# A change to a kernel

A Trainium2 kernel in Tile. Each change is traced through the code before it is run; then its result is given, and at the end why.

## The inputs

From the reference program:

~~~python
D_MODEL = 1024
BATCH = 1
SEQ = 1024
DEPTH = 1
PLE_DIM = 256
A_WIDTH = D_MODEL // 4
A_DK = 64
A_DV = 64
A_HEADS = A_WIDTH // A_DV
A_CHUNK = 16
B_WIDTH = D_MODEL // 4
B_CH = 64
B_GROUPS = B_WIDTH // B_CH
B_CHUNK = 128
C_WIDTH = D_MODEL // 2
C_NOPE = 64
C_ROPE = 32
C_V = 64
C_HEADS = C_WIDTH // C_V
C_Q_RANK = 384
C_KV_RANK = 256
Q_BLOCK = 128
ROPE_THETA = 10000.0
MIX_WIDTH = A_WIDTH + B_WIDTH + C_WIDTH
IN_SIZES = (A_WIDTH, A_WIDTH, A_WIDTH, A_WIDTH, B_WIDTH, B_WIDTH, C_Q_RANK, C_KV_RANK, C_ROPE)
IN_COLS = sum(IN_SIZES)
IN_SPLITS = tuple(int(s) for s in np.cumsum(IN_SIZES)[:-1])
D_FF = int(math.ceil(8 * D_MODEL / 3 / 256)) * 256
LN_EPS = 1e-5
RMS_EPS = 1e-6
DEEPNORM_ALPHA = (2 * DEPTH) ** 0.25
DEEPNORM_BETA = (8 * DEPTH) ** -0.25
kernel_name = "hybrid_hgrn2_sgu_mla_deepnorm"
_first_inputs = setup_inputs
_narrow_inputs = setup_inputs
~~~

The reference program's inputs, by name, type and shape:

~~~text
x: float32 [1, 1024, 1024]
p: float32 [1, 1, 1024, 256]
positions: int32 [1, 1024]
ln_in_g: float32 [1024]
ln_in_b: float32 [1024]
w_in: float32 [1, 1024, 2208]
hgrn_lb_logits: float32 [1, 256]
hgrn_norm_g: float32 [1, 256]
sgu_ln_g: float32 [1, 256]
sgu_ln_b: float32 [1, 256]
sgu_w_s: float32 [1, 4, 128, 128]
sgu_b_s: float32 [1, 4, 128]
mla_q_norm_g: float32 [1, 384]
mla_w_uq: float32 [1, 384, 768]
mla_kv_norm_g: float32 [1, 256]
mla_w_ukv: float32 [1, 256, 1024]
w_out: float32 [1, 1024, 1024]
ln1_g: float32 [1, 1024]
ln1_b: float32 [1, 1024]
w_gate_up: float32 [1, 1024, 5632]
w_down: float32 [1, 2816, 1024]
ple_w_gate: float32 [1, 1024, 1024]
ple_w_proj: float32 [1, 256, 1024]
ln2_g: float32 [1, 1024]
ln2_b: float32 [1, 1024]
~~~

## The kernel

This version passes the check below. Parts that the changes do not touch are left out, as marked.

~~~python
import math
from contextlib import ExitStack
import numpy as np
import concourse.bass as bass
import concourse.tile as tile
from concourse import mybir
F32 = mybir.dt.float32
F32R = mybir.dt.float32r
BF16 = mybir.dt.bfloat16
I32 = mybir.dt.int32
AF = mybir.ActivationFunctionType
ALU = mybir.AluOpType
AX = mybir.AxisListType
P = 128
S = 1024
D = 1024
NT = S // P
NK = D // P
FF = 2816
NF = FF // P
LN_EPS = 1e-5
RMS_EPS = 1e-6
ALPHA = 2.0 ** 0.25
QSCALE = 96.0 ** -0.5
NEG = -1e30
LEVELS = (1, 2, 4, 8, 16, 32, 64)
INV2PI = 1.0 / (2.0 * math.pi)
PIECES = []
# ... lines 29 to 36 left out
def build(tc, A, out):
    nc = tc.nc
    ctx = ExitStack()
    with ctx:
        cp = ctx.enter_context(tc.tile_pool(name="cp", bufs=1))
        wpool = ctx.enter_context(tc.tile_pool(name="wpool", bufs=1))
        xp = ctx.enter_context(tc.tile_pool(name="xp", bufs=1, reuse_waits="tile"))
        front = ExitStack()
        mp = front.enter_context(tc.tile_pool(name="mp", bufs=1, reuse_waits="tile"))
        pp = front.enter_context(tc.tile_pool(name="pp", bufs=1, space=bass.MemoryType.PSUM, reuse_waits="tile"))
        dp = ctx.enter_context(tc.tile_pool(name="dp", bufs=1, space=bass.MemoryType.DRAM))
        uid = [0]
        def nm(s):
            uid[0] += 1
            return f"{s}_{uid[0]}"
        def pg(shape=(P, 1024), dt=F32, n="pg"):
            return mp.tile(list(shape), dt, tag="pg", name=nm(n), bufs=8)
        def big(shape, dt=F32, n="big"):
            return mp.tile(list(shape), dt, tag="big", name=nm(n), bufs=4)
        def hslot(shape, dt=F32R, n="hs"):
            return mp.tile(list(shape), dt, tag="hs", name=nm(n), bufs=4)
        def smt(tag, bufs):
            def f(shape, dt=F32, n=tag):
                return mp.tile(list(shape), dt, tag=tag, name=nm(n), bufs=bufs)
            return f
# ... lines 62 to 64 left out
        def ld(shape, dt=F32, n="ld"):
            return xp.tile(list(shape), dt, tag="X", name=nm(n), bufs=2)
        def sm(shape, dt=F32, n="sm"):
            return xp.tile(list(shape), dt, tag="XM", name=nm(n), bufs=2)
        def ti(tag, w=8, bufs=4):
            return cp.tile([P, w], F32, tag="ti" + tag, name=nm("ti" + tag), bufs=bufs)
        def psu(n="u"):
            return pp.tile([P, 1024], F32, tag="u", name=nm(n), bufs=2)
        def psb(n="b"):
            return pp.tile([P, 512], F32, tag="b", name=nm(n), bufs=2)
        def psc(n="c"):
            return pp.tile([P, 512], F32, tag="c", name=nm(n), bufs=1)
        def psd(n="d"):
            return pp.tile([P, 512], F32, tag="d", name=nm(n), bufs=1)
        def dram(shape, n):
            return dp.tile(list(shape), F32, name=nm(n))
        mm = nc.tensor.matmul
        act = nc.scalar.activation
        V = nc.vector
        G = nc.gpsimd
        dma = nc.sync.dma_start
        sdma = nc.scalar.dma_start
        def sub_lo(eng, lo, src, hi):
            eng.tensor_tensor(out=lo, in0=src, in1=hi, op=ALU.subtract)
        npage = [0]
        def wpage(src, w=1024, gain=None, spot=None):
            raw = wpool.tile([P, 1024], F32, tag="raw", name=nm("raw"), bufs=3)
            dma(out=raw[:, :w], in_=src)
            pool, tag, bufs = spot or (wpool, "W", 10)
            hi = pool.tile([P, 1024], F32R, tag=tag, name=nm("whi"), bufs=bufs)
            lo = pool.tile([P, 1024], F32R, tag=tag, name=nm("wlo"), bufs=bufs)
            npage[0] += 1
            if gain is None:
                nc.scalar.copy(out=hi[:, :w], in_=raw[:, :w])
                sub_lo(G if npage[0] % 4 == 0 else V, lo[:, :w], raw[:, :w], hi[:, :w])
            else:
                act(out=hi[:, :w], in_=raw[:, :w], func=AF.Copy, scale=gain)
                V.scalar_tensor_tensor(out=lo[:, :w], in0=raw[:, :w], scalar=gain, in1=hi[:, :w],
                                       op0=ALU.mult, op1=ALU.subtract)
            return hi, lo
        def const(name, shape, dt=F32):
            t = cp.tile(list(shape), dt, name=nm(name))
            dma(out=t, in_=A[name])
            return t
        mhalf = cp.tile([P, 8], F32, name="mhalf")
        G.memset(mhalf, -0.5)
        def rstd_of(r, var, eps, mul=1.0):
            G.tensor_scalar(out=r, in0=var, scalar1=mul, scalar2=eps, op0=ALU.mult, op1=ALU.add)
            G.tensor_tensor(out=r, in0=r, in1=mhalf[:, :r.shape[1]], op=ALU.pow)
        def ln_stats(src, width, tag):
            k = width // min(width, 512)
            w = width // k
            st = cp.tile([P, k, 6], F32, tag="bn" + tag, name=nm("bnst"), bufs=1)
            for i in range(k):
                V.bn_stats(out=st[:, i, :], in_=src[:, i * w:(i + 1) * w])
            t = ti(tag)
            V.bn_aggr(out=t[:, 0:2], in_=st)
            rstd_of(t[:, 2:3], t[:, 1:2], LN_EPS)
            return t
        def ln_apply(dst, src, t, g, b, eng=None):
            if eng is not None:
                V.scalar_tensor_tensor(out=t[:, 3:4], in0=t[:, 0:1], scalar=-1.0, in1=t[:, 2:3],
                                       op0=ALU.mult, op1=ALU.mult)
                act(out=dst, in_=src, func=AF.Identity, scale=t[:, 2:3], bias=t[:, 3:4])
                V.tensor_tensor(out=dst, in0=dst, in1=g, op=ALU.mult)
                eng.tensor_tensor(out=dst, in0=dst, in1=b, op=ALU.add)
                return
            V.scalar_tensor_tensor(out=dst, in0=src, scalar=t[:, 0:1], in1=g, op0=ALU.subtract, op1=ALU.mult)
            V.scalar_tensor_tensor(out=dst, in0=dst, scalar=t[:, 2:3], in1=b, op0=ALU.mult, op1=ALU.add)
        def to_hT(src, t, hThi, hTlo):
            ps = psu("hT")
            for k in range(NK):
                nc.tensor.transpose(out=ps[:, k * P:(k + 1) * P], in_=src[:, k * P:(k + 1) * P], identity=ident)
            v = ps.rearrange("p (k n) -> p k n", k=NK)
            c = (t % 4) * P
            dh = hThi[t // 4][:, :, c:c + P]
            nc.scalar.copy(out=dh, in_=v)
            V.tensor_tensor(out=hTlo[t // 4][:, :, c:c + P], in0=v, in1=dh, op=ALU.subtract)
        def new_hT():
            hi = [hslot([P, NK, 512], n="hThi") for _ in range(2)]
            lo = [hslot([P, NK, 512], n="hTlo") for _ in range(2)]
            return hi, lo
# ... lines 147 to 158 left out
        def ple_pair(k):
            hl = big([P, 2, S], F32R, n="pT")
            for pairs, name, hi, lo, eng in ((pT, "pT", hl[:, 0, :], hl[:, 1, :], V),
                                             (wp, "w_pp", pg(dt=F32R, n="wph"), pg(dt=F32R, n="wpl"), G)):
                raw = wpool.tile([P, 1024], F32, tag="raw", name=nm("raw"), bufs=3)
                dma(out=raw, in_=A[name][k])
                nc.scalar.copy(out=hi, in_=raw)
                sub_lo(eng, lo, raw, hi)
                pairs.append((hi, lo))
        def x_load(t):
            xt = pg(n="x")
            dma(out=xt, in_=A["x"][t])
            return xt
# ... lines 172 to 180 left out
        def ple(t, hf):
            ps = (psc, psd)[hf]("ple")
            c = slice(hf * 512, hf * 512 + 512)
            tc_ = slice(t * P, (t + 1) * P)
            for k in range(2):
                mm(ps, pT[k][0][:, tc_], wp[k][0][:, c], start=(k == 0), stop=False)
                mm(ps, pT[k][0][:, tc_], wp[k][1][:, c], start=False, stop=False)
                mm(ps, pT[k][1][:, tc_], wp[k][0][:, c], start=False, stop=(k == 1))
            o = smH([P, 512], n="plo")
            nc.scalar.copy(out=o, in_=ps)
            dma(out=pl_d[t][:, c], in_=o)
        def w_in_T(i):
            return wpage(A["w_inT"][i])
        def nat_mm(ps, t, pages, width):
            n = 0
            for (hi, lo, ks) in pages:
                for j, k in enumerate(ks):
                    th = hThi[t // 4][:, k, (t % 4) * P:(t % 4 + 1) * P]
                    tl = hTlo[t // 4][:, k, (t % 4) * P:(t % 4 + 1) * P]
                    wh = hi[:, j * width:(j + 1) * width]
                    wl = lo[:, j * width:(j + 1) * width]
                    mm(ps, th, wh, start=(k == 0), stop=False)
                    mm(ps, th, wl, start=False, stop=False)
                    mm(ps, tl, wh, start=False, stop=(k == NK - 1))
        def nat_pages(name, width, per):
            pages = []
            k = 0
            i = 0
            while k < NK:
                ks = list(range(k, min(k + per, NK)))
                hi, lo = wpage(A[name][i][:, :len(ks) * width], len(ks) * width)
                pages.append((hi, lo, ks))
                k += per
                i += 1
            return pages
        def x_tile(t):
            xt = xts[t] if t < len(xts) else x_load(t)
            mv = ln_stats(xt, D, "l")
            ln_apply(xt, xt, mv, lnin[:, 0, :], lnin[:, 1, :], V)
            dma(out=h_d[t], in_=xt)
            to_hT(xt, t, hThi, hTlo)
        ai_pages = nat_pages("w_ai", 512, 2)
        norm_g = cp.tile([P, 256], F32, name="norm_g")
        dma(out=norm_g, in_=A["rows256"][0:1, 2, :].partition_broadcast(P))
        for t in range(NT):
# ... lines 226 to 231 left out
            nc.scalar.copy(out=vg[:, :256], in_=ps[:, :256])
            act(out=vg[:, 256:], in_=ps[:, 256:], func=AF.Silu)
            G.tensor_tensor(out=vg[:, 256:], in0=vg[:, 256:], in1=norm_g, op=ALU.mult)
            dma(out=v_d[t // 2][:, t % 2, :], in_=vg[:, :256])
# ... lines 236 to 238 left out
        cmask = cp.tile([P, P], BF16, name="cmask")
        V.tensor_copy(out=cmask, in_=cmaskf)
        identb = cp.tile([P, P], BF16, name="identb")
        V.tensor_copy(out=identb, in_=ident)
        lbt = cp.tile([P, 8], F32, name="lbt")
        dma(out=lbt[:, 0:2], in_=A["lbl"])
        V.tensor_tensor(out=lbt[:, 2:4], in0=lbt[:, 0:2], in1=lbt[:, 0:2], op=ALU.subtract)
        act(out=lbt[:, 2:4], in_=lbt[:, 2:4], func=AF.Exp)
        V.reciprocal(out=lbt[:, 4:6], in_=lbt[:, 2:4])
        V.tensor_tensor(out=lbt[:, 4:6], in0=lbt[:, 4:6], in1=lbt[:, 2:4], op=ALU.mult)
# ... lines 249 to 251 left out
        invf = cp.tile([P, 16], F32, name="invf")
        dma(out=invf, in_=A["invf"][0:1, :].partition_broadcast(P))
        posf = cp.tile([P, NT], F32, name="posf")
        V.tensor_copy(out=posf, in_=pos_i)
        NP_ = len(PIECES)
# ... lines 257 to 266 left out
        U = big([P, 2 * NP_, P], n="U")
# ... lines 268 to 286 left out
        t4 = t3[:, :, None, :].to_broadcast([P, NT, 4, 16])
        act(out=C4[:, :, :, 0:16], in_=c4, func=AF.Sin)
        act(out=C4[:, :, :, 16:32], in_=c4, func=AF.Sin)
        act(out=S4[:, :, :, 0:16], in_=t4, func=AF.Sin)
        act(out=S4[:, :, :, 16:32], in_=t4, func=AF.Sin, scale=-1.0)
        CS = []
        for nmx, src in (("C", C4), ("S", S4)):
            ps = psu("CS")
            for t in range(NT):
                nc.tensor.transpose(out=ps[:, t * P:(t + 1) * P],
# ... lines 297 to 300 left out
        CT, ST = CS
        def T_mm(pss, page):
            hi, lo = page
            for k in range(NK):
                wh = hi[:, k * P:(k + 1) * P]
                wl = lo[:, k * P:(k + 1) * P]
                for hf in range(2):
                    mm(pss[hf], wh, hThi[hf][:, k, :], start=(k == 0), stop=False)
                    mm(pss[hf], wh, hTlo[hf][:, k, :], start=False, stop=False)
                for hf in range(2):
                    mm(pss[hf], wl, hThi[hf][:, k, :], start=False, stop=(k == NK - 1))
        Fg, Kg, Qg = [], [], []
        for g in range(2):
            f = pg(n="f")
            kk = pg(n="k")
            pu = psu("af")
            pss = [pu[:, 0:512], pu[:, 512:1024]]
            T_mm(pss, w_in_T(g))
            for hf in range(2):
                c = slice(hf * 512, hf * 512 + 512)
                act(out=f[:, c], in_=pss[hf], func=AF.Sigmoid)
            V.tensor_scalar(out=f, in0=f, scalar1=lbt[:, 2 + g:3 + g], scalar2=lbt[:, 6 + g:7 + g],
                            op0=ALU.mult, op1=ALU.add)
# ... lines 324 to 326 left out
        for g in range(2):
            q = big([P, 2, S], n="q")
            G.memset(q[0:64, 1, :], 0.0)
            G.memset(q[64:128, 0, :], 0.0)
            pu = psu("aq")
            pss = [pu[:, 0:512], pu[:, 512:1024]]
            T_mm(pss, w_in_T(2 + g))
            for hf in range(2):
                c = slice(hf * 512, hf * 512 + 512)
                for hh in range(2):
                    r = slice(hh * 64, hh * 64 + 64)
                    act(out=q[r, hh, c], in_=pss[hf][r, :], func=AF.Silu)
            Qg.append(q)
        mski = sm([P, 64 * len(LEVELS)], I32, n="mski")
        dma(out=mski, in_=A["lmask"])
        masks = cp.tile([P, 64 * len(LEVELS)], mybir.dt.uint8, name="masks")
        V.tensor_copy(out=masks, in_=mski)
        Sc = [big([P, 4, 4, P], n="S") for _ in range(2)]
        for tp in range(4):
            ps = psu("dg")
            for tt in range(2):
                t = tp * 2 + tt
# ... lines 349 to 355 left out
        HF = S // 2
# ... lines 357 to 361 left out
        T = [[Fg[g][:, hf * HF:(hf + 1) * HF] for hf in range(2)] for g in range(2)]
        Tl = [pg(n="Tl") for _ in range(2)]
        Toff = 0
        for li, l in enumerate(LEVELS):
            nb = 64 // l
            n = HF // (2 * l)
            for hf in range(2):
                ps = psu("lv")
                for tt in range(4):
                    t = hf * 4 + tt
# ... lines 372 to 393 left out
        def put_mix(src, t, nt, k0, psf, smf):
            w = nt * 256
            ps = psf("mx")
            for j in range(2 * nt):
                nc.tensor.transpose(out=ps[:, j * P:(j + 1) * P], in_=src[:, j * P:(j + 1) * P], identity=ident)
            m = smf([P, 512], n="m")
            nc.scalar.copy(out=m[:, :w], in_=ps[:, :w])
            for j in range(nt):
                dma(out=mix_d[t // 4][t % 4 + j, :, k0:k0 + 2, :],
                    in_=m[:, j * 256:(j + 1) * 256].rearrange("p (k n) -> p k n", k=2))
        kvs = pg([P, NT, 2, 64], n="kvs")
        for tp in range(4):
            vv = ld([P, 2, 256], n="vk")
            dma(out=vv, in_=v_d[tp])
            pk = psc("kE")
            for tt in range(2):
                t = 2 * tp + tt
# ... lines 411 to 414 left out
            nc.scalar.copy(out=kE, in_=pk)
            pv = psc("kv")
            for tt in range(2):
                for g in range(2):
# ... lines 419 to 430 left out
        for t in range(NT):
            ps = psb("cq")
            nat_mm(ps[:, :384], t, q_pages, 384)
            cn = sm([P, 384], n="cn")
            ss = ti("c")
            act(out=cn, in_=ps[:, :384], func=AF.Square, accum_out=ss[:, 0:1])
            r = ss[:, 1:2]
            rstd_of(r, ss[:, 0:1], RMS_EPS, 1.0 / 384)
            act(out=cn, in_=ps[:, :384], func=AF.Copy, scale=r)
            dma(out=cn_d[t][:, 0:384], in_=cn)
        sgp = pg(n="sgp")
# ... lines 442 to 452 left out
        def hgrn_out(tp):
# ... lines 454 to 456 left out
            dma(out=gg, in_=g_d[tp])
            po = psc("ho")
            for tt in range(2):
                t = 2 * tp + tt
# ... lines 461 to 467 left out
            o = smH([P, 512], n="os")
            ss = ti("h", 16)
            for h in range(8):
                c = slice(h * 64, h * 64 + 64)
                act(out=o[:, c], in_=po[:, c], func=AF.Square, accum_out=ss[:, h:h + 1])
            r = ss[:, 8:16]
            rstd_of(r, ss[:, 0:8], RMS_EPS, 1.0 / 64)
            o3 = o.rearrange("p (h v) -> p h v", h=8)
            V.tensor_tensor(out=o3, in0=po.rearrange("p (h v) -> p h v", h=8), in1=r[:, :, None].to_broadcast([P, 8, 64]), op=ALU.mult)
            V.tensor_tensor(out=o, in0=o, in1=gg.rearrange("p t c -> p (t c)"), op=ALU.mult)
            put_mix(o, 2 * tp, 2, 0, psu, smH)
        def sgu(t):
            ps = psb("gb")
            nat_mm(ps, t, b_pages, 512)
            uv = smS([P, 512], n="uv")
            act(out=uv, in_=ps, func=AF.Gelu)
            mv = ln_stats(uv[:, 256:], 256, "g")
            ln_apply(uv[:, 256:], uv[:, 256:], mv, sgu_g, sgu_b)
            pz = psd("z")
            for c in range(4):
                mm(pz[:, c * 64:(c + 1) * 64], wsT[:, c, :], uv[:, 256 + c * 64:256 + (c + 1) * 64],
                   start=True, stop=True)
            for c in range(4):
                V.scalar_tensor_tensor(out=uv[:, c * 64:(c + 1) * 64], in0=pz[:, c * 64:(c + 1) * 64],
                                       scalar=bsT[:, c:c + 1], in1=uv[:, c * 64:(c + 1) * 64],
                                       op0=ALU.add, op1=ALU.mult)
            put_mix(uv, t, 1, 2, psd, smX)
        for tp in range(4):
            hgrn_out(tp)
# ... lines 497 to 499 left out
        for t in range(NT):
            ps = psb("ck")
            nat_mm(ps[:, :288], t, k_pages, 288)
            cn = sm([P, 288], n="cn")
            ss = ti("c")
            act(out=cn[:, :256], in_=ps[:, :256], func=AF.Square, accum_out=ss[:, 0:1])
            r = ss[:, 1:2]
            rstd_of(r, ss[:, 0:1], RMS_EPS, 1.0 / 256)
            act(out=cn[:, :256], in_=ps[:, :256], func=AF.Copy, scale=r)
            V.tensor_copy(out=cn[:, 256:288], in_=ps[:, 256:288])
            dma(out=cn_d[t][:, 384:672], in_=cn)
# ... lines 511 to 514 left out
        ckT = hslot([P, 2, 2, S], n="ckT")
        kraw = pg(n="kraw")
        perm = ld([P, P], n="perm")
        dma(out=perm, in_=A["perm"])
        for t in range(NT):
            cn = pg(n="cnl")
            dma(out=cn[:, :672], in_=cn_d[t])
            ps = psu("ct")
            for k in range(6):
                w = P if k < 5 else 32
                nc.tensor.transpose(out=ps[:w, k * P:(k + 1) * P], in_=cn[:, k * P:k * P + w], identity=ident)
            c = slice(t * P, (t + 1) * P)
# ... lines 527 to 532 left out
            for src, dh, dl in parts:
                nc.scalar.copy(out=dh, in_=src)
            nc.scalar.copy(out=kraw[:32, c], in_=ps[:32, 640:768])
            for src, dh, dl in parts:
                V.tensor_tensor(out=dl, in0=src, in1=dh, op=ALU.subtract)
        def cq_of(a, k, c):
            return cqT[k][:, a, c]
        def ck_of(a, k, c):
            return ckT[:, a, k, c]
        def lat_T(pss, pages, col, cT, nk):
            for k in range(nk):
                hi, lo = pages[k]
                wh, wl = hi[:, col:col + P], lo[:, col:col + P]
                for hf in range(2):
                    c = slice(hf * 512, hf * 512 + 512)
                    mm(pss[hf], wh, cT(0, k, c), start=(k == 0), stop=False)
                    mm(pss[hf], wh, cT(1, k, c), start=False, stop=False)
                for hf in range(2):
                    c = slice(hf * 512, hf * 512 + 512)
                    mm(pss[hf], wl, cT(0, k, c), start=False, stop=(k == nk - 1))
        def put_T(pss, dst):
            for hf in range(2):
                hl = pg([P, 2, 512], F32R, n="phl")
                nc.scalar.copy(out=hl[:, 0, :], in_=pss[hf])
                V.tensor_tensor(out=hl[:, 1, :], in0=pss[hf], in1=hl[:, 0, :], op=ALU.subtract)
                dma(out=dst[:, :, hf * 512:hf * 512 + 512], in_=hl.bitcast(F32))
        ukv = [wpage(A["w_ukv"][k], gain=gkv[:, k:k + 1]) for k in range(2)]
        uq = [wpage(A["w_uq"][k], 768, gain=gq[:, k:k + 1]) for k in range(3)]
        V2 = [hslot([P, 4, 1024], n="V2") for _ in range(2)]
        for t in range(NT):
            ps = psb("v")
            for k in range(2):
                hi, lo = ukv[k]
                th, tl = ck_of(0, k, slice(t * P, (t + 1) * P)), ck_of(1, k, slice(t * P, (t + 1) * P))
                mm(ps, th, hi[:, 512:], start=(k == 0), stop=False)
                mm(ps, th, lo[:, 512:], start=False, stop=False)
                mm(ps, tl, hi[:, 512:], start=False, stop=(k == 1))
            v4 = V2[t // 4][:, t % 4].rearrange("p (h two v) -> p h two v", two=2, v=64)
            p3 = ps.rearrange("p (h v) -> p h v", v=64)
            nc.scalar.copy(out=v4[:, :, 0, :], in_=p3)
            V.tensor_tensor(out=v4[:, :, 1, :], in0=p3, in1=v4[:, :, 0, :], op=ALU.subtract)
        def rotate(src, n, hf, dst):
            c = slice(hf * 512, hf * 512 + 512)
            a = smS([P, 512], n="ra")
            b = smH([P, 512], n="rb")
            V.tensor_tensor(out=b[:n], in0=src, in1=ST[:n, c], op=ALU.mult)
            V.tensor_tensor(out=a[:n], in0=src, in1=CT[:n, c], op=ALU.mult)
            pw = (psc, psd)[hf]("rot")
            mm(pw[:n], perm[:n, :n], b[:n], start=True, stop=True)
            V.tensor_tensor(out=a[:n], in0=pw[:n], in1=a[:n], op=ALU.add)
            hl = pg([P, 2, 512], F32R, n="rhl")
            nc.scalar.copy(out=hl[:n, 0, :], in_=a[:n])
            sub_lo(G, hl[:n, 1, :], a[:n], hl[:n, 0, :])
            dma(out=dst[:, :, c], in_=hl[:n].bitcast(F32))
        def qk_load(h):
            qk = hslot([P, 4, S], n="qk")
            r0 = (h % 2) * 64
            r1 = (h % 4) * 32
            dma(out=qk[64:96, 0:2, :].bitcast(F32), in_=qr_d[h // 4][r1:r1 + 32])
            dma(out=qk[0:64, 2:4, :].bitcast(F32), in_=kn_d[h // 2][r0:r0 + 64])
            dma(out=qk[64:96, 2:4, :].bitcast(F32), in_=kr_d)
            dma(out=qk[0:64, 0:2, :].bitcast(F32), in_=qn_d[h // 2][r0:r0 + 64])
            return qk
        def q_rope(j):
            pu = psu("qa")
            pa = [pu[:, 0:512], pu[:, 512:1024]]
            lat_T(pa, uq, 512 + j * P, cq_of, 3)
            for hf in range(2):
                rotate(pa[hf], P, hf, qr_d[j])
        def k_nope(i):
            pss = [psb("kn"), psb("kn")]
            lat_T(pss, ukv, i * P, ck_of, 2)
            put_T(pss, kn_d[i])
        def q_nope(i):
            pu = psu("qn")
            pss = [pu[:, 0:512], pu[:, 512:1024]]
            lat_T(pss, uq, i * P, cq_of, 3)
            put_T(pss, qn_d[i])
        q_rope(0)
        k_nope(0)
        q_nope(0)
        for hf in range(2):
            rotate(kraw[:32, hf * 512:hf * 512 + 512], 32, hf, kr_d)
        qks = [qk_load(0)]
        q_rope(1)
        for i in range(1, 4):
            k_nope(i)
            q_nope(i)
        npt = [0]
        wo = []
        def mix_first():
            r = []
            for u in range(2):
                hi = (ld, sm)[u]([P, 4, P], F32R, n="mixh")
                lo = (ld, sm)[u]([P, 4, P], F32R, n="mixl")
                mr = lo.bitcast(F32)
                dma(out=mr, in_=mix_d[0][0][:, 4 * u:4 * u + 4])
                nc.scalar.copy(out=hi, in_=mr)
                sub_lo(V, lo, mr, hi)
                r.append((hi, lo))
            return [[r[k // 4][a][:, k % 4] for k in range(NK)] for a in range(2)]
        for h in range(8):
            if h >= 2 and len(wo) < 5:
                wo.append(wpage(A["w_out"][len(wo)]))
            if h < 7:
                qks.append(qk_load(h + 1))
            qk = qks[h]
            r0 = (h % 2) * 64
            for ix, i in enumerate((1, 0, 2, 3)):
                PTh = big([P, 8, 256], F32R, n="PTh")
                PTl = big([P, 8, 256], F32R, n="PTl")
                for c in range(2):
                    qb = 2 * i + c
                    n = (qb + 1) * P
                    ps = psu("sc")
                    qs = slice(qb * P, n)
                    np_ = (n + 511) // 512
                    wp = 320 if n == 640 else min(n, 512)
                    for pc in range(np_):
                        a0 = pc * wp
                        a1 = min(n, a0 + wp)
                        lastp = pc == np_ - 1
                        o = ps[:, pc * 512:pc * 512 + a1 - a0]
                        mm(o, qk[0:96, 0, qs], qk[0:96, 2, a0:a1], start=True, stop=False)
                        mm(o, qk[0:96, 0, qs], qk[0:96, 3, a0:a1], start=False, stop=False)
                        if lastp:
                            mm(o[:, a1 - a0 - P:a1 - a0], identb, cmask, start=False, stop=False)
                        mm(o, qk[0:96, 1, qs], qk[0:96, 2, a0:a1], start=False, stop=True)
                    pv = ps.rearrange("p (a n) -> p a n", a=2)[:, :, :320] if n == 640 else ps[:, :n]
                    m = ti("am", 1)
                    V.tensor_reduce(out=m, in_=pv, axis=AX.XY if n == 640 else AX.X, op=ALU.max, negate=True)
                    pr = pg(n="P")
                    prv = pr[:, :n].rearrange("p (a n) -> p a n", a=2) if n == 640 else pr[:, :n]
                    ss = ti("as", 1)
                    act(out=prv, in_=pv, func=AF.Exp, bias=m, scale=1.0, accum_out=ss)
                    rc = ti("ar", 1)
                    V.reciprocal(out=rc, in_=ss)
                    G.tensor_scalar(out=pr[:, :n], in0=pr[:, :n], scalar1=rc, scalar2=1.0, op0=ALU.mult, op1=ALU.mult)
                    for j0 in range(0, qb + 1, 4):
                        j1 = min(qb + 1, j0 + 4)
                        npt[0] += 1
                        pt = (psb if npt[0] % 3 else psc)("pt")
                        for j in range(j0, j1):
                            nc.tensor.transpose(out=pt[:, (j - j0) * P:(j - j0 + 1) * P],
# ... lines 677 to 682 left out
                if ix % 2 == 0:
                    pa = psd("av")
                co = (i % 2) * 256
                nj = 2 * i + 2
                for j in range(nj):
                    c0 = P if j == nj - 1 else 0
                    vs = V2[j // 4][:, j % 4, h * P:(h + 1) * P]
                    mm(pa[:, co + c0:co + 256], vs, PTh[:, j, c0:], start=(j == 0), stop=False)
# ... lines 691 to 704 left out
        def split(hi, lo, src):
            nc.scalar.copy(out=hi, in_=src)
            sub_lo(V, lo, src, hi)
        mid = ExitStack()
        sp = ctx.enter_context(tc.tile_pool(name="sp", bufs=1, reuse_waits="tile"))
        hb = ctx.enter_context(tc.tile_pool(name="hb", bufs=1, reuse_waits="tile"))
        pb = mid.enter_context(tc.tile_pool(name="pb", bufs=1, space=bass.MemoryType.PSUM, reuse_waits="tile"))
        def s2k(n):
            return sp.tile([P, 512], F32, tag="S", name=nm(n), bufs=3)
        def act_tile(shape, n):
            return sp.tile(list(shape), F32, tag="act", name=nm(n), bufs=3)
        def hb_tile(shape, n):
            return hb.tile(list(shape), F32R, tag="HB", name=nm(n), bufs=16)
        class Block:
            def __init__(self, n, new=None):
                self.t = [[(new or hb_tile)([P, 2, 512], n) for _ in range(2)] for _ in range(2)]
            def at(self, part, k, c=slice(None)):
                return self.t[part][k // 2][:, k % 2, c]
            def fill(self, src, c):
                for u in range(2):
                    split(self.t[0][u][:, :, c], self.t[1][u][:, :, c], src[:, 2 * u:2 * u + 2])
        def ps_(tag, n):
            return pb.tile([P, 512], F32, tag=tag, name=nm(n), bufs=2)
        op_ctx = ExitStack()
        op = op_ctx.enter_context(tc.tile_pool(name="op", bufs=1, reuse_waits="tile"))
        ln1 = op.tile([P, 2, D], F32, tag="ln1", name="ln1t", bufs=1)
        HB = {(i, j): Block(f"B{i}{j}") for j in range(2) for i in range(2)}
        def mix_load(t):
            mx = op.tile([P, 2, NK, P], F32R, tag="mix", name=nm("mixT"), bufs=2)
            mr = mx[:, 1].bitcast(F32)
            dma(out=mr, in_=mix_d[t // 4][t % 4])
            nc.scalar.copy(out=mx[:, 0], in_=mr)
            sub_lo(V, mx[:, 1], mr, mx[:, 0])
            return [[mx[:, a, k] for k in range(NK)] for a in range(2)]
        def h_transposed(t, h1):
            for hf in range(2):
                cs = slice(hf * 512, hf * 512 + 512)
                ah = s2k("ah")
                act(out=ah, in_=h1[:, cs], func=AF.Copy, scale=ALPHA)
                dma(out=ah_d[t][:, cs], in_=ah)
            pt = pb.tile([P, 1024], F32, tag="T", name=nm("hT"), bufs=1)
# ... lines 746 to 756 left out
        for t in range(NT):
            hx = act_tile([P, D], "hx")
            mx = mix0 if t == 0 else mix_load(t)
            dma(out=hx, in_=h_d[t])
            if t == 0:
                dma(out=ln1[:, 0, :], in_=A["ln1"][0:1, :].partition_broadcast(P))
                dma(out=ln1[:, 1, :], in_=A["ln1"][1:2, :].partition_broadcast(P))
            h1 = op.tile([P, D], F32, tag="h1", name=nm("h1"), bufs=2)
# ... lines 765 to 780 left out
            mv = ln_stats(h1, D, "l")
            ln_apply(h1, h1, mv, ln1[:, 0, :], ln1[:, 1, :], G if t < 6 else V)
            waiting = (t, h1)
        raw7 = h_transposed(*waiting)
        op_ctx.close()
        gu_ctx = ExitStack()
        gu = gu_ctx.enter_context(tc.tile_pool(name="gu", bufs=1, reuse_waits="tile"))
        def t2(tag, bufs, n=None):
            return gu.tile([P, 512], F32, tag=tag, name=nm(n or tag), bufs=bufs)
        TB = {}
        nsum = [0]
        def sums_of_h(c4, rb=None):
            c = slice(c4 * P, (c4 + 1) * P)
            def load(t):
                nsum[0] += 1
                raw = (gu.tile([P, NK, P], F32, tag="st", name=nm("hTl"), bufs=2) if nsum[0] % 3 else
                       act_tile([P, NK, P], "hTl"))
                dma(out=raw, in_=hT_d[t])
                return raw
# ... lines 800 to 802 left out
            def diff(i, a, b):
                d = s2k("t").rearrange("p (k n) -> p k n", n=P)
                V.tensor_tensor(out=d, in0=a, in1=b, op=ALU.subtract)
                TB[i].fill(d, c)
                return d
            diff(3, rb[:, 4:8], rb[:, 0:4])
            t1 = diff(1, rb[:, 0:4], ra[:, 0:4])
            s2 = diff(2, rb[:, 4:8], t1)
            diff(4, ra[:, 4:8], s2)
        for i in (1, 2, 4):
            TB[i] = Block(f"T{i}", lambda shape, n: gu.tile(list(shape), F32R, tag="TB", name=nm(n), bufs=12))
        def gate_mm(ps, wq, lhs):
            for k in range(NK):
                w = [wq[k // 2][a][:, (k % 2) * 512:(k % 2) * 512 + 512] for a in range(2)]
                mm(ps, lhs(0, k), w[0], start=(k == 0), stop=False)
                mm(ps, lhs(0, k), w[1], start=False, stop=False)
                mm(ps, lhs(1, k), w[0], start=False, stop=(k == NK - 1))
        wq = [wpage(A["w_pg"][u]) for u in range(4)]
        for n, t in enumerate((4, 5, 6, 7, 0, 1, 2, 3)):
            pl = t2("cp", 3, "pl")
            dma(out=pl, in_=pl_d[t][:, :512])
            hx = ld([P, 512], n="hx")
            dma(out=hx, in_=ah_d[t][:, :512])
            ps = ps_("ZYW"[n % 3], "pgt")
            c = slice((t % 4) * P, (t % 4 + 1) * P)
            gate_mm(ps, wq, lambda part, k: HB[k // 4, t // 4].at(part, k % 4, c))
            sg = sm([P, 512], n="sg")
            act(out=sg, in_=ps, func=AF.Sigmoid)
            V.tensor_tensor(out=sg, in0=pl, in1=sg, op=ALU.mult)
            V.tensor_tensor(out=sg, in0=hx, in1=sg, op=ALU.add)
            dma(out=r_d[t], in_=sg)
            if n == 3:
                TB[3] = Block("T3")
            if n >= 3 and n < 7:
                sums_of_h(*((3, raw7), (0,), (1,), (2,))[n - 3])
        HOP = {1: HB[0, 0], 2: HB[1, 0], 3: HB[1, 1], 4: TB[4], 5: TB[1], 6: TB[2], 7: TB[3]}
        def wpair(src, pool=None, tag="W", bufs=10):
            w = (pool or wpool).tile([P, 2, 512], F32R, tag=tag, name=nm("wp"), bufs=bufs)
            split(w[:, 0, :], w[:, 1, :], src)
            return w
        def block_sums(a11, a12, a21, a22, sign, new):
            s1 = new("s1")
            s2 = new("s2")
            s3 = new("s3")
            s4 = new("s4")
            if sign > 0:
                G.tensor_tensor(out=s1, in0=a21, in1=a22, op=ALU.add)
                G.tensor_tensor(out=s2, in0=s1, in1=a11, op=ALU.subtract)
                G.tensor_tensor(out=s3, in0=a11, in1=a21, op=ALU.subtract)
                G.tensor_tensor(out=s4, in0=a12, in1=s2, op=ALU.subtract)
                return {1: a11, 2: a12, 7: s3, 6: s2, 4: a22, 5: s1, 3: s4}
            G.tensor_tensor(out=s1, in0=a12, in1=a11, op=ALU.subtract)
            G.tensor_tensor(out=s2, in0=a22, in1=s1, op=ALU.subtract)
            G.tensor_tensor(out=s3, in0=a22, in1=a12, op=ALU.subtract)
            G.tensor_tensor(out=s4, in0=a21, in1=s2, op=ALU.subtract)
            return {1: a11, 2: a21, 7: s3, 6: s2, 4: s4, 5: s1, 3: a22}
        ORDER = (1, 2, 6, 7, 5, 4, 3)
        BANK = {1: "Y", 6: "Y", 5: "Y", 3: "Y", 2: "Z", 7: "W", 4: "W"}
        OPENS = (1, 2, 7)
        def first_sums():
            pair = [act_tile([P, 2, 512], "s") for _ in range(2)]
            free = [pair[k // 2][:, k % 2] for k in range(4)]
            return lambda n: free.pop(0)
        class Group:
            def __init__(self, f):
                self.f = f
                pages = []
                for src in (A["w_gu"][f], A["w_gu"][NF + f]):
                    raw = wpool.tile([P, 1024], F32, tag="raw", name=nm("raw"), bufs=3)
                    dma(out=raw, in_=src)
                    pages.append(raw)
                g, u = pages
                ops = block_sums(g[:, :512], g[:, 512:], u[:, :512], u[:, 512:], 1, s2k if f else first_sums())
                self.w = {m: wpair(ops[m]) for m in ORDER}
                self.ps = {}
                self.x = act_tile([P, 1024], "x")
            def product(self, m):
                bank = BANK[m]
                if m in OPENS:
                    self.ps[bank] = ps_(bank, bank)
                o = self.ps[bank]
                w, b = self.w[m], HOP[m]
                for k in range(4):
                    ks = slice(k * P, (k + 1) * P)
                    mm(o, w[:, 0, ks], b.at(0, k), start=(m in OPENS and k == 0), stop=False, skip_group_check=True)
                    mm(o, w[:, 0, ks], b.at(1, k), start=False, stop=False, skip_group_check=True)
                    mm(o, w[:, 1, ks], b.at(0, k), start=False, stop=(k == 3), skip_group_check=True)
                x = self.x
                if m in (1, 7, 6):
                    c = t2("cp", 3)
                    nc.scalar.copy(out=c, in_=o)
                    setattr(self, f"c{m}", c)
                elif m == 2:
                    self.g0 = ld([P, 512], n="g")
                    V.tensor_tensor(out=self.g0, in0=o, in1=self.c1, op=ALU.add)
                    act(out=self.g0, in_=self.g0, func=AF.Silu)
                elif m == 4:
                    V.tensor_tensor(out=x[:, :512], in0=o, in1=self.c6, op=ALU.add)
                    V.tensor_tensor(out=x[:, :512], in0=x[:, :512], in1=self.g0, op=ALU.mult)
                elif m == 5:
                    V.tensor_tensor(out=x[:, 512:], in0=o, in1=self.c7, op=ALU.add)
                elif m == 3:
                    g1 = ld([P, 512], n="g")
                    act(out=g1, in_=o, func=AF.Silu)
                    V.tensor_tensor(out=x[:, 512:], in0=x[:, 512:], in1=g1, op=ALU.mult)
        def down_operands(j, x0, x1):
            a11, a21, a12, a22 = x0[:, :512], x0[:, 512:], x1[:, :512], x1[:, 512:]
            s = {1: a11, 2: a12, 4: a22}
            def step(m, in0=None, in1=None, how=None):
                def run():
                    if in0 is not None:
                        a, b = (s[q] if isinstance(q, int) else q for q in (in0, in1))
                        s[m] = sm([P, 512], n="s")
                        G.tensor_tensor(out=s[m], in0=a, in1=b, op=how)
                    st = (hb_tile([P, 2, 2, 256], "st") if j == NF // 2 - 1 else
                          gu.tile([P, 2, 2, 256], F32R, tag="st", name=nm("st"), bufs=2))
                    sv = s[m].rearrange("p (q n) -> p q n", q=2)
                    split(st[:, :, 0, :], st[:, :, 1, :], sv)
                    sdma(out=a_d[j][m].rearrange("q p a n -> p q a n"), in_=st.bitcast(F32))
                return run
            return [step(5, a21, a22, ALU.add), step(1), step(6, 5, a11, ALU.subtract), step(2),
                    step(3, a12, 6, ALU.subtract), step(4), step(7, a11, a21, ALU.subtract)]
        CHUNKS = [(0, 1), (2, 3), (4, 5), (6, 7), (8, 9), (10,)]
        def a_load(js):
            at = [{}, {}]
            for p in range(2):
                for m in ORDER:
                    at[p][m] = hb_tile([P, len(js), 2, 256], "A")
                    for u, j in enumerate(js):
                        dma(out=at[p][m][:, u].bitcast(F32), in_=a_d[j][m][p])
            return at
        prev = None
        done = []
        steps = []
        def finish(g):
            g.product(3)
            done.append(g.x)
            if g.f % 2:
                steps.extend(down_operands(g.f // 2, done[-2], done[-1]))
        for f in range(NF):
            g = Group(f)
            g.product(1)
            if prev is not None:
                finish(prev)
            for m in ORDER[1:-1]:
                g.product(m)
                if steps:
                    steps.pop(0)()
            prev = g
        first = a_load(CHUNKS[0])
        finish(prev)
        for step in steps:
            step()
        gu_ctx.close()
        mid.close()
        dn_ctx = ExitStack()
        dn = dn_ctx.enter_context(tc.tile_pool(name="dn", bufs=1, reuse_waits="tile"))
        pd = dn_ctx.enter_context(tc.tile_pool(name="pd", bufs=1, space=bass.MemoryType.PSUM, reuse_waits="tile"))
        DBUFS = {"Y": 4, "Z": 2, "W": 2}
        r_t = [None] * NT
        nw = [0, 0]
        def d2(tag, bufs, n=None):
            return dn.tile([P, 512], F32, tag=tag, name=nm(n or tag), bufs=bufs)
        class Down:
            def __init__(self, i, at, bt, opens):
                self.i, self.at, self.bt, self.ps, self.opens = i, at, bt, {}, opens
                for t in (i, i + 4):
                    if r_t[t] is None:
                        r_t[t] = dn.tile([P, D], F32, tag="r", name=nm("r"), bufs=NT)
            def product(self, m):
                bank = BANK[m]
                if m in OPENS:
                    self.ps[bank] = pd.tile([P, 512], F32, tag=bank, name=nm("d" + bank), bufs=DBUFS[bank])
                o = self.ps[bank]
                cs = slice((self.i % 2) * P, (self.i % 2 + 1) * P)
                a = self.at[self.i // 2][m]
                n = len(self.bt)
                for k in range(n):
                    b = self.bt[k][m]
                    mm(o, a[:, k, 0, cs], b[:, 0, :], start=(m in OPENS and k == 0), stop=False, skip_group_check=True)
                    mm(o, a[:, k, 0, cs], b[:, 1, :], start=False, stop=False, skip_group_check=True)
                    mm(o, a[:, k, 1, cs], b[:, 0, :], start=False, stop=(k == n - 1), skip_group_check=True)
                r0, r1 = r_t[self.i], r_t[self.i + 4]
                r = {1: r0[:, :512], 2: r0[:, :512], 7: r1[:, 512:], 6: r1[:, :512], 4: r1[:, :512],
                     5: r1[:, 512:], 3: r0[:, 512:]}[m]
                if self.opens and m in (1, 7, 6):
                    nc.scalar.copy(out=r, in_=o)
                elif self.opens and m == 3:
                    V.tensor_copy(out=r, in_=o)
                elif m in (1, 7, 6):
                    nw[1] += 1
                    c = (ld if nw[1] % 7 < 2 else sm)([P, 512], n="cp") if nw[1] % 7 < 4 else d2("cp", 3)
                    nc.scalar.copy(out=c, in_=o)
                    G.tensor_tensor(out=r, in0=r, in1=c, op=ALU.add)
                else:
                    V.tensor_tensor(out=r, in0=r, in1=o, op=ALU.add)
        pending = []
        rest = [0, 4, 1, 5, 2, 6, 3, 7]
        def close_pair(pair):
            for d in pair:
                d.product(3)
        for ci, js in enumerate(CHUNKS):
            at, bt = first if ci == 0 else a_load(js), []
            for j in js:
                raws = []
                for f in (2 * j, 2 * j + 1):
                    raw = wpool.tile([P, 1024], F32, tag="raw", name=nm("raw"), bufs=3)
                    dma(out=raw, in_=A["w_dn"][f])
                    raws.append(raw)
                w0, w1 = raws
                ops = block_sums(w0[:, :512], w0[:, 512:], w1[:, :512], w1[:, 512:], -1, s2k)
                b = {}
                for m in ORDER:
                    nw[0] += 1
                    b[m] = wpair(ops[m]) if nw[0] % 16 < 10 else wpair(ops[m], dn, "WC", 6)
                bt.append(b)
            for pair in [(0, 1), (2, 3)]:
                pair = [Down(i, at, bt, ci == 0) for i in pair]
                for d in pair:
                    d.product(1)
                if pending:
                    close_pair(pending.pop())
                for m in ORDER[1:-1]:
                    for d in pair:
                        d.product(m)
                pending.append(pair)
                if rest and ci > 0:
                    for t in (rest.pop(0), rest.pop(0)):
                        rd = act_tile([P, D], "rd")
                        dma(out=rd[:, :512], in_=r_d[t])
                        dma(out=rd[:, 512:], in_=ah_d[t][:, 512:])
                        G.tensor_tensor(out=r_t[t], in0=r_t[t], in1=rd, op=ALU.add)
        ln2 = []
        for u in range(2):
            raw = act_tile([P, D], "ln2")
            dma(out=raw, in_=A["ln2"][u:u + 1, :].partition_broadcast(P))
            ln2.append(raw)
        wq = [wpage(A["w_pg"][4 + u], spot=(dn, "WC", 6) if u == 0 else None) for u in range(4)]
        def gate_load(t):
            hi, lo = (hb_tile([P, NK, P], "hs") for _ in range(2))
            hr = lo.bitcast(F32)
            dma(out=hr, in_=hT_d[t])
            nc.scalar.copy(out=hi, in_=hr)
            sub_lo(V, lo, hr, hi)
            return hi, lo
        def gate(t, hs):
            pl = ld([P, 512], n="pl")
            dma(out=pl, in_=pl_d[t][:, 512:])
            bank = "ZW"[t // 4]
            ps = pd.tile([P, 512], F32, tag=bank, name=nm("pgt"), bufs=DBUFS[bank])
            sg = sm([P, 512], n="sg")
            gate_mm(ps, wq, lambda part, k: hs[part][:, k])
            act(out=sg, in_=ps, func=AF.Sigmoid)
            return pl, sg
        def norm_of(t, pl, sg, on_act):
            r = r_t[t]
            rh = r[:, 512:]
            mv = ti("l")
            if not on_act:
                st = cp.tile([P, 2, 6], F32, tag="bnl", name=nm("bnst"), bufs=1)
                V.bn_stats(out=st[:, 0, :], in_=r[:, :512])
            V.tensor_tensor(out=sg, in0=pl, in1=sg, op=ALU.mult)
            V.tensor_tensor(out=rh, in0=rh, in1=sg, op=ALU.add)
            if on_act:
                junk = act_tile([P, D], "junk")
                act(out=junk, in_=r, func=AF.Identity, accum_out=mv[:, 4:5])
                act(out=mv[:, 0:1], in_=mv[:, 4:5], func=AF.Copy, scale=1.0 / D)
                act(out=mv[:, 5:6], in_=mv[:, 4:5], func=AF.Copy, scale=-1.0 / D)
                act(out=junk, in_=r, func=AF.Square, bias=mv[:, 5:6], scale=1.0, accum_out=mv[:, 6:7])
                rstd_of(mv[:, 2:3], mv[:, 6:7], LN_EPS, 1.0 / D)
            else:
                V.bn_stats(out=st[:, 1, :], in_=rh)
                V.bn_aggr(out=mv[:, 0:2], in_=st)
                V.tensor_scalar(out=mv[:, 1:2], in0=mv[:, 1:2], scalar1=1.0, scalar2=LN_EPS, op0=ALU.mult,
                                op1=ALU.add)
                G.tensor_tensor(out=mv[:, 2:3], in0=mv[:, 1:2], in1=mhalf[:, 0:1], op=ALU.pow)
            return t, mv
        def norm_out(t, mv):
            r = r_t[t]
            for hf in range(2):
                cs = slice(hf * 512, hf * 512 + 512)
                ln_apply(r[:, cs], r[:, cs], mv, ln2[0][:, cs], ln2[1][:, cs])
                dma(out=out[t][:, cs], in_=r[:, cs])
        TE = (0, 4, 1, 5, 2, 6, 3, 7)
# ... lines 1087 to 1114 left out
    def tpages(m):
        n = m.shape[1] // P
        return c(m.reshape(m.shape[0] // P, P, n, P).transpose(2, 1, 0, 3).reshape(n, P, -1))
    def npages(m, per):
        k, wd = m.shape[0] // P, m.shape[1]
        m = m.reshape(k, P, wd)
        n = -(-k // per)
        o = np.zeros((n, P, per * wd), f32)
        for i in range(n):
            for j in range(per):
                if i * per + j < k:
                    o[i, :, j * wd:(j + 1) * wd] = m[i * per + j]
        return o
# ... lines 1128 to 1165 left out
def kernel(**inputs):
    import concourse.bacc as bacc
    from concourse.bass_utils import run_bass_kernel_spmd
    arrays = _layout(inputs)
    nc = bacc.Bacc("TRN2", target_bir_lowering=False, num_devices=1)
    A = {n: nc.dram_tensor(f"in_{n}_dram", v.shape, mybir.dt.from_np(v.dtype), kind="ExternalInput").ap()
         for n, v in arrays.items()}
    out = nc.dram_tensor("out_0_dram", (NT, P, D), F32, kind="ExternalOutput").ap()
    with tile.TileContext(nc, schedule_with_timeline_sim=True) as tc:
        build(tc, A, out)
    r = run_bass_kernel_spmd(nc, [{f"in_{n}_dram": v for n, v in arrays.items()}], core_ids=[0])
    return r.results[0]["out_0_dram"].reshape(1, S, D)
~~~

## The check

Each version is built for the chip and then run in the instruction-level simulator with its race detector on. The run must end, and the outputs must be finite and agree with the reference within bounds. A version can fail by a data race, a semaphore race, a deadlock, NaN or inf, wrong values, a read of memory that it has not written, or a refusal by the build. The simulator fills memory that was never written with NaN and refuses most reads of bytes that still belong to an earlier tile. Tile gives a tile its slot at its first write; tiles of one tag take their slots in the order in which the code first writes them, while other ready work may be reordered; a deadlock over slots is found when the kernel is built. The race detector takes semaphore waits and drains, with what follows from them, as order. Queue order serves between TensorE's matmuls and transposes, except in the row-tile case below; on another engine it does not order a compute instruction's write after an earlier compute instruction's read, whatever the distance. It also counts as data races, when nothing orders them, two engines on one PSUM bank and 32-partition quadrant, reads included; two matmuls from different row tiles of one tiling mode into one bank and quadrant; and two Pool instructions in which different Q7 cores both read or both write the same 16 partitions, the cores being counted from each operand's start partition. A wait on an engine's compute instruction covers its earlier compute instructions. Most reads of SBUF or PSUM bytes last written under another tensor's name are refused, padding included.

## Change 1, to the kernel above

~~~diff
--- before.py
+++ after.py
@@ -604,8 +604,11 @@
             lat_T(pss, ukv, i * P, ck_of, 2)
             put_T(pss, kn_d[i])
         def q_nope(i):
-            pu = psu("qn")
-            pss = [pu[:, 0:512], pu[:, 512:1024]]
+            if i < 3:
+                pu = psu("qn")
+                pss = [pu[:, 0:512], pu[:, 512:1024]]
+            else:
+                pss = [psc("qn"), psd("qn")]
             lat_T(pss, uq, i * P, cq_of, 3)
             put_T(pss, qn_d[i])
         q_rope(0)
@@ -618,6 +621,8 @@
         for i in range(1, 4):
             k_nope(i)
             q_nope(i)
+        warm = ti("am", 1)
+        act(out=warm, in_=kraw[:, S - 1:S], func=AF.Exp)
         npt = [0]
         wo = []
         def mix_first():
@@ -857,6 +862,7 @@
             G.tensor_tensor(out=s4, in0=a21, in1=s2, op=ALU.subtract)
             return {1: a11, 2: a21, 7: s3, 6: s2, 4: s4, 5: s1, 3: a22}
         ORDER = (1, 2, 6, 7, 5, 4, 3)
+        DORDER = (1, 2, 7, 6, 4, 5, 3)
         BANK = {1: "Y", 6: "Y", 5: "Y", 3: "Y", 2: "Z", 7: "W", 4: "W"}
         OPENS = (1, 2, 7)
         def first_sums():
@@ -922,11 +928,11 @@
                 return run
             return [step(5, a21, a22, ALU.add), step(1), step(6, 5, a11, ALU.subtract), step(2),
                     step(3, a12, 6, ALU.subtract), step(4), step(7, a11, a21, ALU.subtract)]
-        CHUNKS = [(0, 1), (2, 3), (4, 5), (6, 7), (8, 9), (10,)]
+        CHUNKS = [(0,), (1, 2), (3, 4), (5, 6), (7, 8), (9, 10)]
         def a_load(js):
             at = [{}, {}]
             for p in range(2):
-                for m in ORDER:
+                for m in DORDER:
                     at[p][m] = hb_tile([P, len(js), 2, 256], "A")
                     for u, j in enumerate(js):
                         dma(out=at[p][m][:, u].bitcast(F32), in_=a_d[j][m][p])
@@ -1012,7 +1018,7 @@
                 w0, w1 = raws
                 ops = block_sums(w0[:, :512], w0[:, 512:], w1[:, :512], w1[:, 512:], -1, s2k)
                 b = {}
-                for m in ORDER:
+                for m in DORDER:
                     nw[0] += 1
                     b[m] = wpair(ops[m]) if nw[0] % 16 < 10 else wpair(ops[m], dn, "WC", 6)
                 bt.append(b)
@@ -1022,7 +1028,7 @@
                     d.product(1)
                 if pending:
                     close_pair(pending.pop())
-                for m in ORDER[1:-1]:
+                for m in DORDER[1:-1]:
                     for d in pair:
                         d.product(m)
                 pending.append(pair)
~~~

### Trace

1. Hunks in order.
- `q_nope`: for i = 3 the two halves move from the PSUM tag `u` to one `c` bank and one `d` bank, each `[P, 512]` fp32.
- After the `k_nope`/`q_nope` loop: `warm = ti("am", 1)` takes a `[P, 1]` tile in `cp`, tag `tiam`. A ScalarE Exp writes it from `kraw[:, S - 1:S]`.
- New tuple `DORDER = (1, 2, 7, 6, 4, 5, 3)`.
- `CHUNKS` becomes 1, 2, 2, 2, 2, 2 pairs. The tiles of `a_load` are first written in `DORDER`.
- The weight operands `b[m]` of the down phase are written in `DORDER` (tags `W`, `WC`, and through `block_sums` tag `S`).
- The products of the down phase run in `DORDER[1:-1]`.

2. `q_nope(3)`: do the new banks carry the right shape, and can they be obtained? `lat_T` writes `pss[hf]`, 512 fp32 columns, which is 2 KiB and one bank. The Trainium skill's PSUM page limits a matmul output to one bank, and this meets it. The tags `c` and `d` have one buffer each. Their last users are the `rotate` calls of `q_rope(1)`, whose `V.tensor_tensor(out=a[:n], in0=pw[:n], ...)` ends each bank's use. Nothing in that add depends on `q_nope(3)`. `put_T` reads both banks by ScalarE and VectorE, then they are free for `psc("pt")` and `psd("av")`. Each group opens with `start=(k == 0)` in its own bank, so neither clears the other's bits. Closed.

3. `warm`, output side: `[P, 1]` fp32 in SBUF, tag `tiam` with 4 buffers and the same width as `m = ti("am", 1)`. It has no reader, so its slot is free after the Exp. No slot wait arises.

4. `warm`, input side: who writes `kraw[:, S - 1:S]`, that is, column 1023 of all 128 partitions?
- The allocation is `kraw = pg(n="kraw")`, shape `[P, 1024]`, tag `pg`, 8 buffers.
- The only printed writer is `nc.scalar.copy(out=kraw[:32, c], in_=ps[:32, 640:768])`. Trip t = 0 writes columns 0 to 127, t = 4 columns 512 to 639 and t = 7 columns 896 to 1023, always on partitions 0 to 31.
- The source has only 32 rows as well: at k = 5, `w = 32` and the transpose writes `ps[:32, 640:768]`.
- The other printed uses are `rotate(kraw[:32, ...], 32, hf, kr_d)`, reads of partitions 0 to 31.
Column 1023 is therefore written on partitions 0 to 31 and has no printed writer on 32 to 127.

5. Could partitions 32 to 127 hold something under the name `kraw`? Lines 527 to 532 are left out. They stand between `c = slice(...)` and the loop over `parts`, so they lead up to `parts`, whose entries get `dh` and `dl` from PSUM. The line for `kraw` is separate and printed, and no reader before this change needed more than 32 rows. The tag `pg` has been used by earlier tiles such as `x`, `f`, `k`, `Tl` and `kvs`. Those upper bytes thus either belong to an earlier tile's name or were never written. The check refuses the first kind of read, and the second, a read of memory that it has not written, fails it too.

6. Does a dependency or the instruction narrow the read? `act(out=warm, in_=kraw[:, S - 1:S], func=AF.Exp)` has a 128-partition output and a 128-partition input. No slice cuts it to 32. Ordering after the copy of t = 7 covers only rows 0 to 31. The unused result does not prevent the access itself. The 96 rows are read on every schedule.

7. `DORDER` and the PSUM sums. Bank `Y` sees 1, 6, 5, 3 under both orders. `W` sees 7, 4 under both. `Z` sees 2. The sums read at each product are hence equal to the old ones. For `opens`, product 7 copies into `r1[:, 512:]` before 5 adds there, 6 copies into `r1[:, :512]` before 4 adds, and 1 copies before 2 adds. Values hold.

8. `block_sums` with three `S` buffers and four sums: can s4 get a slot? Sign −1 gives `7: s3, 6: s2, 4: s4, 5: s1`. `s4` itself reads s2, and s1 is now held until product 5's operand, which comes after 4's. s3 is read only by the operand of 7, third in `DORDER` and ahead of 4. Slots come from a free pool, so the slot of s3 serves s4. No cycle.

9. Chunk sizes. 7 + 5·14 = 77 operands, as before. Any 16 consecutive values of `nw[0]` split as 10 `W` and 6 `WC`. In a two-pair chunk the first products need operands up to the eighth, while the previous chunk's two `b[3]` remain live. That span from position 7 to position 22 is 16 values, which fits. For chunk 1 the span is 7 to 15. Tag `HB` has 16 slots for 14 tiles, and only `at[1][3]` of the old chunk must outlast the first product.

10. `a_load((0,))`: the tile is `[P, 1, 2, 256]`, filled at u = 0 from `a_d[0]`, and `product` reads k = 0 only because `len(self.bt)` is 1. The `start` and `stop` flags both fall in that trip. `a_d[10]` is read only in the last chunk, after the steps that write it. `rest` still starts at ci = 1, by which point r_t 0, 4, 1 and 5 are complete and chunk 0's pair (2, 3) is closed within that trip.

11. Weighing: the reordered down phase and the new PSUM banks hold up in the printed lines. The added Exp reads 96 partitions of `kraw` that have no printed writer. It stands before attention and before the whole down phase, and it does not depend on the schedule. The forecast is a refused read of unwritten or foreign bytes. The residual doubt is a left-out line that fills `kraw`.

Verdict before the run: it reads memory that it has not written, or goes out of bounds (chance of passing: 4 in 100).

### Result

The version read memory that it had not written, or went out of bounds.

~~~text
RuntimeError: Attempt to read data for sbuf tensor kraw_401_2618 (id: 257) accessed memory that's potentially conflicting with
  - k_172_921 (line 53, 
~~~

## Trying a fix

Steps 4 to 6 found this fault: `kraw_401_2618` is the tensor that the `warm` Exp reads on all partitions, and `k_172_921` is an earlier `pg` tile whose bytes remain on rows 32 to 127. The message is cut after "line 53,". The read must stop at row 32.

~~~diff
--- before.py
+++ after.py
@@ -623,5 +623,5 @@
             q_nope(i)
         warm = ti("am", 1)
-        act(out=warm, in_=kraw[:, S - 1:S], func=AF.Exp)
+        act(out=warm[:32], in_=kraw[:32, S - 1:S], func=AF.Exp)
         npt = [0]
         wo = []
~~~

The Exp now reads only rows 0 to 31 of column 1023, which the copy of t = 7 writes, and its output has the same 32 rows. Nothing reads `warm`, and no tile changes its size or tag. The failure arose when the kernel ran, so the build had accepted the slots. The remaining risk is a race or wrong value in the reordered down phase, which the first fault could hide; its sums and counts hold in the printed code. Chance of passing: 88 in 100.

The patched version passed the check.

The run confirms that keeping the `warm` Exp to 32 rows cures the fault; the patched version was not run on a chip. The Exp keeps its place, and only 96 rows of an unused result are given up. The printed lines show no other place to mend. The moved banks, the new chunks and `DORDER` passed together, so no run proves any of them alone.

## Why change 1 failed

The check's own rule decides: most reads of bytes last written under another tensor's name are refused, and the Exp's read of `kraw` is one of them. Before the change, each printed read of `kraw` stopped at row 32.

On a chip the result would likely be unharmed (not run). `warm` has no reader, and the activation reads `kraw` without changing it. The Trainium skill's ScalarE page describes ACTIVATE as elementwise, with NaN and infinity giving set results, so stale inputs would only put unused values in `warm`.

The trace in hindsight. The forecast was right, by the real cause. Steps 4 to 6 decided it, and step 5 listed `k` among possible earlier owners.

Step 10 is false in "r_t 0, 4, 1 and 5 are complete": chunk 0 has only opened them, and chunks 1 to 5 still add to them. Its ordering conclusion stands, because these are all additions. These counts of step 9 hold on recounting: 77 operands, the span of 16 values from 7 to 22, and 14 tiles in 16 slots.

Step 5 leaned on left-out lines; the result settles that doubt. The patched version keeps `q_nope(3)` and the down-phase order, so steps 2 and 7 to 10 end rightly for the check.

To carry over. When a change adds or widens a read of a tile, compare the partitions and columns that it reads with those that the tile's own earlier writes cover, even if nothing uses the result.
